# A change to a kernel

A Trainium2 kernel in raw Bass. Each change is traced through the code before it is run; then its result is given, and at the end why.

## The inputs

From the reference program:

~~~python
D_MODEL = 1024
BATCH = 1
SEQ = 256
DEPTH = 2
N_MIXERS = 4
RMS_EPS = 1e-6
HEAD_DIM = 64
N_BUCKETS = 32
MAX_DISTANCE = 1024
N_BIAS_HEADS = D_MODEL // HEAD_DIM
POOL_WINDOWS = (2, 4, 8, 16)
N_POOL_GROUPS = len(POOL_WINDOWS)
POOL_GROUP = D_MODEL // N_POOL_GROUPS
DIL_PAIRS = ((128, 1), (512, 4), (2048, 16))
DIL_HEADS = D_MODEL // HEAD_DIM
DIFF_HEADS = D_MODEL // (2 * HEAD_DIM)
Q_BLOCK = 128
GQA_Q_HEADS = D_MODEL // HEAD_DIM
GQA_KV_HEADS = 4
GQA_WINDOW = 128
D_FF = 7 * D_MODEL // 2
N_EXPERTS = 8
TOP_K = 2
kernel_name = "hybrid_interleaved_encoder"
_drawn_inputs = setup_inputs
def setup_inputs(seed: int = 0) -> dict:
    key = jax.random.key(seed)
    ks = jax.random.split(key, 24)
    f32 = jnp.float32
    def nrm(k, shape, scale):
        return jax.random.normal(k, shape, f32) * scale
    n_a = len(range(0, DEPTH, N_MIXERS))
    n_b = len(range(1, DEPTH, N_MIXERS))
    n_c = len(range(2, DEPTH, N_MIXERS))
    n_d = len(range(3, DEPTH, N_MIXERS))
    n_f = len(range(0, DEPTH, 2))
    n_m = len(range(1, DEPTH, 2))
    D = D_MODEL
    n_dil = len(DIL_PAIRS)
    gqa_cols = (GQA_Q_HEADS + 2 * GQA_KV_HEADS) * HEAD_DIM
    return {
        "x": nrm(ks[0], (BATCH, SEQ, D), 1.0),
        "rel_bias": nrm(ks[1], (N_BUCKETS, N_BIAS_HEADS), 0.5),
        "norm_mix": 1.0 + nrm(ks[2], (DEPTH, D), 0.1),
        "norm_ffn": 1.0 + nrm(ks[3], (DEPTH, D), 0.1),
        "norm_final": 1.0 + nrm(ks[4], (D,), 0.1),
        "a_w_in": nrm(ks[5], (n_a, D, D), D ** -0.5),
        "a_w_group": nrm(ks[6], (n_a, N_POOL_GROUPS, POOL_GROUP, POOL_GROUP), POOL_GROUP ** -0.5),
        "a_scale": 1.0 + nrm(ks[7], (n_a, D), 0.1),
        "a_w_out": nrm(ks[8], (n_a, D, D), D ** -0.5),
        "b_w_in": nrm(ks[9], (n_b, D, n_dil * 3 * DIL_HEADS * HEAD_DIM), D ** -0.5),
        "b_w_out": nrm(ks[10], (n_b, DIL_HEADS * HEAD_DIM, D), (DIL_HEADS * HEAD_DIM) ** -0.5),
        "c_w_in": nrm(ks[11], (n_c, D, 3 * D), D ** -0.5),
        "c_lambda": nrm(ks[12], (n_c, 4, HEAD_DIM), 0.1),
        "c_subln": 1.0 + nrm(ks[13], (n_c, 2 * HEAD_DIM), 0.1),
        "c_w_out": nrm(ks[14], (n_c, D, D), D ** -0.5),
        "d_w_in": nrm(ks[15], (n_d, D, gqa_cols), D ** -0.5),
        "d_sink": nrm(ks[16], (n_d, GQA_Q_HEADS), 1.0),
        "d_w_out": nrm(ks[17], (n_d, GQA_Q_HEADS * HEAD_DIM, D), (GQA_Q_HEADS * HEAD_DIM) ** -0.5),
        "f_w_gate_up": nrm(ks[18], (n_f, D, 2 * D_FF), D ** -0.5),
        "f_w_down": nrm(ks[19], (n_f, D_FF, D), D_FF ** -0.5),
        "m_router": nrm(ks[20], (n_m, D, N_EXPERTS), D ** -0.5),
        "m_w_gate_up": nrm(ks[21], (n_m, N_EXPERTS, D, 2 * D_FF), D ** -0.5),
        "m_w_down": nrm(ks[22], (n_m, N_EXPERTS, D_FF, D), D_FF ** -0.5),
    }
def setup_inputs(seed=0):
    import zlib
    import numpy as np
    out = dict(_drawn_inputs(seed))
    spreads = {}
    factors = {}
    for name, (base, spread) in spreads.items():
        noise = np.random.default_rng([zlib.crc32(name.encode()), seed]).standard_normal(out[name].shape)
        drawn = base * np.exp(spread * noise) if base else spread * noise
        out[name] = __import__('jax').numpy.asarray(drawn.astype(out[name].dtype))
    for name, factor in factors.items():
        out[name] = (out[name] * factor).astype(out[name].dtype)
    return out
~~~

## The kernel

This version passes the check below. Parts that the changes do not touch are left out, as marked.

~~~python
import functools
from contextlib import ExitStack
import concourse.bass as bass
from concourse import mybir
P = 128
RAW = 9
HI = 4
CUT = 3
OVER_RAW = 7
MORE = 2
D = 1024
S = 256
NT = S // P
KD = D // P
FF = 3584
KF = FF // P
SLABS = FF // 512
# ... lines 18 to 23 stand in the diff
LOW = 4
OVER = 4
ITEMS = E + OVER
EPS = 1e-6
SHIFT = 1000.0
BIG = 1.0e30
# ... lines 30 to 38 left out
T_FFN = 9
DOWN = 4 * SLABS
DT = KF // 4
FFN_TILES = DOWN + 2 * DT
T_ATT = T_FFN + FFN_TILES
HALF_TILES = 20
# ... lines 45 to 56 left out
def after(i):
    return i + 1 if isinstance(i, int) else (i[0], i[1], i[2] + 1)
def encoder(nc, x_in, rel_bias, gains_t, norm_ffn, norm_final, a_w_in, a_w_group, a_scale, a_w_out,
            b_w_in, b_w_out, f_w_gate_up, f_w_down, m_router, m_w_gate_up, m_w_down,
            c_ident, c_pool, c_bucket, c_band, c_class, c_tri, c_iota, c_tab, c_dump, out):
    with ExitStack() as ctx:
        sem = lambda name: ctx.enter_context(nc.semaphore(name))
        psum = lambda name: ctx.enter_context(nc.psum_tensor(name, [P, 512], F32))
        arena_bytes = (nc.sbuf_usable_end - nc.sbuf_base - 64) // 64 * 64
        arena = ctx.enter_context(nc.sbuf_tensor("arena", [P, arena_bytes // 4], F32))
        top = [nc.sbuf_base - arena_bytes]
        limit = nc.sbuf_base
        def place(name, shape, dt, parts=P):
            n = 4
            for s in shape:
                n *= s
            t = nc.alloc_sbuf_tensor_at(name, [parts] + list(shape), dt, offset=top[0])
            top[0] += (n + 31) // 32 * 32
            assert top[0] <= limit, (name, top[0] - limit)
            return t
        at_raw = top[0]
        raw = place("raw", [RAW, 2048], F32)
        top[0] = at_raw
# ... lines 80 to 84 left out
        end_gain, top[0] = top[0], at_gain
        biasrev = place("biasrev", [2, 2, 2, S], F32)
        assert top[0] <= end_gain
        top[0] = end_gain
        gainT = place("gainT", [4, KD], F32)
        at_xT = top[0]
        xTh = place("xTh", [KD, S], F32R)
# ... lines 92 to 98 stand in the diff
        router = place("router", [KD, E], F32)
        routg = place("routg", [KD, E], F32)
        rdiag = place("rdiag", [NT, P], F32)
# ... lines 102 to 110 stand in the diff
        at_hn = top[0]
# ... lines 112 to 118 stand in the diff
        mixTh = place("mixTh", [KD, S], F32R)
        mixTl = place("mixTl", [KD, S], F32R)
        yTh = place("yTh", [KD, S], F32R)
        yTl = place("yTl", [KD, S], F32R)
# ... lines 123 to 125 left out
        top[0] = phase
        dTh = place("dTh", [KF, NT, P], F32R)
        dTl = place("dTl", [KF, NT, P], F32R)
        dsilu = place("dsilu", [NT, 512], F32)
        dh = place("dh", [NT, 512], F32)
        top[0] = phase
# ... lines 132 to 141 stand in the diff
        top[0] = at_more
        wlo_more = place("wlo_more", [MORE, 2048], F32R)
        eTh = place("eTh", [KD, P], F32R)
        eTl = place("eTl", [KD, P], F32R)
        at_h = top[0]
        squares = place("squares", [NT, D], F32)
        top[0] = at_h
# ... lines 149 to 166 left out
        end_moe, top[0] = top[0], at_y
        y_out = place("y_out", [D], F32)
        e_tok = place("e_tok", [D], F32)
        top[0] = at_xT
        xT = place("xT", [KD, S], F32)
        top[0] = at_xT
# ... lines 173 to 181 left out
        top[0] = end_moe
        G, U, T, X, Y0, Y1, S0, S1 = (psum(n) for n in ("bG", "bU", "bT", "bX", "bY0", "bY1", "bS0", "bS1"))
# ... lines 184 to 193 left out
        hi_done, lo_done, tile_used = sem("hi_done"), sem("lo_done"), sem("tile_used")
# ... lines 195 to 198 left out
        tx_psum, tx_hi, tx_lo = sem("tx_psum"), sem("tx_hi"), sem("tx_lo")
        u_act, u_dve = sem("u_act"), sem("u_dve")
        mix_psum, mix_hi, mix_lo = sem("mix_psum"), sem("mix_hi"), sem("mix_lo")
        grp_psum, grp_hi, grp_lo = sem("grp_psum"), sem("grp_hi"), sem("grp_lo")
# ... lines 203 to 209 stand in the diff
        pT_psum, pT_sb = sem("pT_psum"), sem("pT_sb")
        pv_done, o_hi, o_lo = sem("pv_done"), sem("o_hi"), sem("o_lo")
        hn_scaled, sq_left, router_gained = sem("hn_scaled"), sem("sq_left"), sem("router_gained")
# ... lines 213 to 228 left out
        right_psum, left_gained = sem("right_psum"), sem("left_gained")
        C_IDENT, C_GAINT, C_BUCKET, C_RELB, C_POOL, C_SCALE, C_BAND, C_CLASS, C_TRI, C_IOTA, C_ROUTER, C_GAIN3, C_GAIN4, C_TAB, C_DUMP = range(15)
        CONST = [
# ... lines 232 to 238 stand in the diff
        ]
        def ffn_tile(gate_up, down, t):
            if t < DOWN:
# ... lines 242 to 261 left out
        def tile_source(t):
# ... lines 263 to 269 left out
            if t < T_MOE:
                half, s = divmod(t - T_ATT, HALF_TILES)
# ... lines 272 to 334 left out
        def backward(t, first, width):
            return bass.AP(t[:].tensor, first + 511, [[width, P], [-1, 512]])
        def wblk_backward(t, b, item=0):
            r, h = slots(t, item)
            low = backward(wlo, r * 2048 + b * 512, RAW * 2048) if r < RAW else backward(
                wlo_more, (r - RAW) * 2048 + b * 512, MORE * 2048)
            return backward(whi, h * 2048 + b * 512, HI * 2048), low
        def mm3(pe, dst, a, b, start, stop):
            pe.matmul(dst, a[0], b[0], start=start, stop=False)
            pe.matmul(dst, a[1], b[0], start=False, stop=False)
            return pe.matmul(dst, a[0], b[1], start=False, stop=stop)
        def tok(h, l, kb, tb):
            return h[:, kb, tb * P:tb * P + P], l[:, kb, tb * P:tb * P + P]
        sets = (G, U, Y0, Y1), (T, X, S0, S1)
        tbanks = T, X, S1
        def score_banks(p, odd):
            return ((Y0, Y1), (T, X))[odd] if p == 0 else ((G, U), (Y0, Y1))[odd]
        block = ctx.enter_context(nc.Block())
        @block.sync
        def _(sp):
# ... lines 355 to 371 left out
            def load_expert(t, n, e, by_half=False):
# ... lines 373 to 375 left out
                sp.wait_ge(tile_used, free_count(t_all, n))
# ... lines 377 to 389 left out
            def load_rev(c):
# ... lines 391 to 393 left out
                if c >= 2:
                    sp.wait_ge(bias_ready, 2 * (c - 1))
                for a in range(4):
                    src = bass.AP(toep_dram.tensor, 2 * c * 512 + a, [[4, 64], [512, 2], [1, S]])
                    sp.dma_start(biasrev[a % 2 * 64:a % 2 * 64 + 64, c % 2, a // 2], src).then_inc(rev_full[c % 2], 16)
            for t in range(1, T_MOE):
                load(t)
                for half in range(2):
                    t0 = T_ATT + half * HALF_TILES
# ... lines 403 to 424 left out
            with sp.Fori(0, OVER) as m:
                with sp.If(m < m_last):
                    sp.wait_ge(hn_out, 32)
                    sp.wait_ge(tile_used, count((m, 1, E), FFN_TILES, T_MOE))
# ... lines 429 to 434 left out
                    sp.nop()
            sp.wait_ge(out_ready[0], 1)
            store(sp, 0)
# ... lines 438 to 449 stand in the diff
                    pool.wait_ge(logit_done, h - 3)
                for qt in range(2):
# ... lines 452 to 464 stand in the diff
                sl = slice(h * 512, h * 512 + 512)
                for tb in range(NT):
                    nc.gpsimd.tensor_tensor(hn[:, tb, sl], x[:, tb, sl], gain[:, 0, sl], ALU.mult).then_inc(hn_done, 1)
# ... lines 468 to 474 left out
            for n in range(E - 1):
                pool.wait_ge(from_ready, n + 1)
                rows = slice(0, HALF_CAP if n % 2 == 0 else P)
                nc.gpsimd.indirect_dma_start(e_tok[rows], None, hn_dram,
                                             bass.IndirectOffsetOnAxis(from_rows[rows, 0:1], 0)).then_inc(e_full, 16)
# ... lines 480 to 482 left out
                for first in range(0, P, width):
                    pool.wait_ge(acc_done, summed)
                    to = slice(first, first + width)
                    nc.gpsimd.indirect_dma_start(acc_dram, bass.IndirectOffsetOnAxis(to_rows[0:width, 0:1], 0), y_out[to],
                                                 None, compute_op=ALU.add).then_inc(acc_done, 16)
# ... lines 488 to 492 left out
        def _(pe):
            def tile_ready(t, item=0):
                pe.wait_ge(lo_done, count(item, FFN_TILES, t + 1))
            def turn_x(n, kh):
# ... lines 497 to 500 left out
                for b, bank in ((0, G), (1, U)) if kh == 0 else ((2, T), (3, X)):
                    for kk in range(2):
                        for tb in range(NT):
# ... lines 504 to 510 stand in the diff
                    for tb in range(NT):
# ... lines 512 to 518 stand in the diff
                    if n < len(after):
                        after[n]()
            KH = [range(0, 4), range(4, 8)]
            def spare(count, rows, cols, bank=S1):
# ... lines 523 to 529 left out
            pe.wait_ge(tx_lo, 2)
# ... lines 531 to 536 left out
            mm.then_inc(tile_used, 1)
            pe.wait_ge(tx_lo, 4)
# ... lines 539 to 542 left out
            mm.then_inc(tile_used, 1)
            pe.wait_ge(c_in[C_BUCKET], 16)
            pe.wait_ge(c_in[C_RELB], 16)
            pe.matmul(S0[0:HEADS, :], relb[:], bucket[:], start=True, stop=True).then_inc(toep_psum, 1)
# ... lines 547 to 559 left out
            for g, bank in enumerate((G, U, Y0, Y1)):
# ... lines 561 to 567 left out
                mm.then_inc(*((tile_used, 1) if g == 3 else (grp_psum, 1)))
            pe.wait_ge(grp_lo, 2)
            dense(T_OUT, yTh, yTl, KH, (T, X), [lambda: pe.wait_ge(grp_lo, 4)])
            dense(T_OUT + 2, yTh, yTl, KH, (Y0, Y1), [lambda: turn_x(1, 0)])
            pe.wait_ge(tx_lo, 6)
# ... lines 573 to 578 left out
            for j in range(SLABS):
# ... lines 580 to 582 left out
                if j == 0:
                    dense(t, xTh, xTl, KH, (G, S0), [lambda: pe.wait_ge(tx_lo, 8)], amid=lambda: turn_x(1, 1))
# ... lines 585 to 593 left out
            for n in range(2):
                for qn, ks in enumerate(down):
# ... lines 596 to 605 left out
                    mm.then_inc(tile_used, 1)
                    if n == 0 and qn == 0:
                        turn_hidden(SLABS - 1, NT, lambda tb: dh[:, tb], NT * SLABS)
                    if n == 1 and qn == DT - 2:
                        turn_x(2, 0)
            pe.wait_ge(tx_lo, 10)
# ... lines 612 to 617 stand in the diff
                t0 = T_ATT + half * HALF_TILES
                def scores(p):
                    pair = half * 4 + p
                    if p == 0:
                        slab_read(9 * half + 7)
                    else:
                        pe.wait_ge(logit_done, 2 * pair)
# ... lines 625 to 637 stand in the diff
                    for b in blocks:
                        mm = mm3(pe, backward(((G, U), (Y0, Y1))[n][tb], 0, 512), tok(oTh, oTl, b, tb), wblk_backward(t0 + 18 + n, b),
                                 start=b == 0, stop=b == 3)
                    return mm
                for s in range(9):
                    n = half * 9 + s
                    banks = sets[s % 2]
                    if s >= 2:
                        slab_read(n - 2)
                    if n == 1:
# ... lines 648 to 655 stand in the diff
                        for cb in range(4):
                            if n == 0 and kh == 0 and cb == 2:
                                turn_x(2, 1)
                            if half == 1 and s == 0 and kh == 0 and cb == 2:
                                pe.wait_ge(x_sum, 6)
                            if n == 0 and kh == 1 and cb == 2:
# ... lines 662 to 668 stand in the diff
                                h_, l_ = wblk(t0 + 2 * s + kh, b)
                                mm = mm3(pe, banks[cb][:, 0:S], (h_[:, cb * P:cb * P + P], l_[:, cb * P:cb * P + P]),
                                         (xTh[:, kb], xTl[:, kb]), start=kb == 0, stop=kb == KD - 1)
                        mm.then_inc(tile_used, 1)
                        if n == 0 and kh == 0:
# ... lines 674 to 679 stand in the diff
                        if qt == 0:
# ... lines 681 to 695 stand in the diff
                    for kt in range(NT):
                        for odd in range(2):
                            h, r = 2 * p + odd, odd * HD
# ... lines 699 to 710 stand in the diff
                project(1, 0, range(3))
                pe.wait_ge(o_lo, 4 * half + 4)
                project(0, 0, [3])
                project(0, 1, [3]).then_inc(tile_used, 1)
# ... lines 715 to 717 left out
                project(1, 0, [3]).then_inc(tile_used, 1)
# ... lines 719 to 741 left out
            pe.matmul(Y1[:, 2 * E:4 * E], tri[:, 1], chosen, start=True, stop=True).then_inc(rank_psum, 1)
            def gather(rows):
                for r, bank in enumerate((G, U, T, X)):
                    for kk in range(2):
                        kb = 2 * r + kk
# ... lines 747 to 758 left out
            def turn_tokens(n):
                width = HALF_CAP if n % 2 == 0 else P
                pe.wait_ge(e_full, 16 * n + 16)
                for b, bank in enumerate((G, U)):
                    for kk in range(4):
                        kb = 4 * b + kk
# ... lines 765 to 845 left out
            def half_item(n, k, amid=lambda g: None, late=lambda: None, by_half=False, before_down=lambda: None):
# ... lines 847 to 858 left out
                def turn(j):
# ... lines 860 to 864 left out
                    for part, rows in enumerate((gate_rows(j), up_rows(j))):
                        for c in range(4):
                            to = slice(part * 256 + c * HALF_CAP, part * 256 + (c + 1) * HALF_CAP)
# ... lines 868 to 899 left out
            def ahead_of(n):
                def amid(g):
# ... lines 902 to 942 left out
        def _(act):
# ... lines 944 to 946 left out
            def copy(dst, src, s, scale=1.0):
                return nc.scalar.activation(dst, src, ACT.Copy, scale=scale).then_inc(s, 1)
# ... lines 949 to 956 left out
            def cut_x(n, kh):
                for b, bank in ((0, G), (1, U)) if kh == 0 else ((2, T), (3, X)):
                    act.wait_ge(tx_psum, 4 * n + b + 1)
                    for kk in range(2):
                        kb = 2 * b + kk
                        last = nc.scalar.activation(xTh[:, kb], bank[:, kk * S:kk * S + S], ACT.Copy,
                                                    scale=gainT[:, n, kb:kb + 1])
# ... lines 964 to 974 left out
            for b in range(4):
                act.wait_ge(first_full[b], 16)
                sl = slice(b * 512, b * 512 + 512)
                nc.scalar.activation(whi[:, 0, sl], raw[:, 0, sl], ACT.Copy).then_inc(*((first_hi, 1) if b < 3 else (hi_done, 1)))
# ... lines 979 to 984 left out
            for n in range(2):
                ahead(2 * n)
                act.wait_ge(tile_used, 2 * n + 2)
# ... lines 988 to 998 left out
            for g, bank in enumerate((G, U, Y0, Y1)):
                if g < 3:
                    act.wait_ge(grp_psum, g + 1)
                else:
                    act.wait_ge(tile_used, T_GROUP + 1)
                for db in range(2):
                    last = nc.scalar.activation(yTh[:, 2 * g + db, :], bank[:, db * S:db * S + S], ACT.Copy,
                                                scale=scaleT[:, 2 * g + db:2 * g + db + 1])
# ... lines 1007 to 1016 left out
            for j in range(SLABS):
                t = T_FFN + 4 * j
                ahead(t)
                for tb in range(NT):
                    act.wait_ge(tile_used, t + 2)
# ... lines 1022 to 1042 left out
            act.wait_ge(rstd_done, 3)
            for half in range(2):
                t0 = T_ATT + half * HALF_TILES
# ... lines 1046 to 1053 stand in the diff
                    if s == 8:
                        exps(0)
# ... lines 1056 to 1064 stand in the diff
                for p in range(HH // 2):
                    pair = half * 4 + p
                    for unit in range(4):
                        n = 4 * pair + unit
# ... lines 1069 to 1075 stand in the diff
                    if p == HH // 2 - 1:
                        ahead(t0 + 17)
                    act.wait_ge(pv_done, pair + 1)
                    copy(oTh[:, p], S0[:, 0:S], o_hi)
                if half == 1:
                    act.wait_ge(bias_ready, HEADS)
                    load_const((C_GAIN3, C_GAIN4))
                    act.wait_ge(pv_done, 2 * (HH // 2))
# ... lines 1084 to 1125 left out
            def y_scaled(n, summed, h):
                act.wait_ge(tile_used, count(n, FFN_TILES, T_MOE + FFN_TILES))
# ... lines 1128 to 1130 left out
            def y_left(n, tiles=FFN_TILES):
                act.wait_ge(tile_used, count(n, FFN_TILES, T_MOE + tiles))
                copy(yh[:, 0:512], Y0[:], y_hi)
            def y_right(n):
                act.wait_ge(tile_used, count(n, FFN_TILES, T_MOE + FFN_TILES))
                copy(y_out[:, 512:D], Y1[:], y_hi)
            def last_tile_hi(t, n):
                r, h = slots(t, n)
                act.wait_ge(tile_used, used_count(t, n, HI))
                for b in range(4):
                    act.wait_ge(*((last_full[b], 16) if b < 3 else full_count(t, n)))
                    sl = slice(b * 512, b * 512 + 512)
                    nc.scalar.activation(whi[:, h, sl], raw_of(r)[:, sl], ACT.Copy).then_inc(last_hi if b < 3 else hi_done, 1)
# ... lines 1144 to 1308 left out
        def _(dve):
            links, sums = [0], [0]
            def link(ins):
                links[0] += 1
                ins.then_inc(chain, 1)
                dve.wait_ge(chain, links[0])
            def stats(n, between=lambda: None):
                link(nc.vector.tensor_tensor_reduce((hn, squares)[n >= 3][:, 0], x[:, 0], x[:, 0], 1.0, 0.0, ALU.mult, ALU.add,
                                                    accum_out=ss[:, 0:1]))
# ... lines 1318 to 1325 left out
            def cut_x(n, kh):
                for b, bank in ((0, G), (1, U)) if kh == 0 else ((2, T), (3, X)):
                    dve.wait_ge(tx_hi, 4 * n + b + 1)
                    for kk in range(2):
                        kb = 2 * b + kk
# ... lines 1331 to 1355 left out
            for n in range(2):
                ahead(2 * n)
                dve.wait_ge(tile_used, 2 * n + 2)
                nc.vector.tensor_scalar(u[:, 1, n * 512:n * 512 + 512], ((U, Y1)[n])[:], rstd[:, 1:2], None,
                                        ALU.mult).then_inc(u_dve, 1)
# ... lines 1361 to 1374 left out
            dve.wait_ge(tile_used, T_OUT + 2)
# ... lines 1376 to 1378 left out
            dve.wait_ge(tile_used, T_FFN)
# ... lines 1380 to 1383 left out
            for j in range(SLABS):
# ... lines 1385 to 1393 left out
                dve.wait_ge(tile_used, t + 4)
                for tb in range(NT):
# ... lines 1396 to 1398 left out
                    nc.vector.scalar_tensor_tensor(dh[:, tb], (U, S1)[tb][:], rstd[:, tb:tb + 1], dsilu[:, tb],
                                                   ALU.mult, ALU.mult).then_inc(h_ready, 1)
                ahead(t + 3)
            for t in range(DOWN, FFN_TILES):
# ... lines 1403 to 1409 left out
                if t == DOWN + DT - 1:
                    dve.wait_ge(tile_used, T_FFN + DOWN + DT)
# ... lines 1412 to 1414 left out
            dve.wait_ge(tile_used, T_ATT)
# ... lines 1416 to 1418 left out
            for tb in range(NT):
                last = nc.vector.tensor_scalar(rdiag[:, tb], ident[:], rstd[:, tb:tb + 1], None, ALU.mult)
            last.then_inc(rdiag_done, 1)
            ahead(T_ATT - 1)
            dve.wait_ge(c_in[C_ROUTER], 16)
            nc.vector.tensor_tensor(routg[:], router[:], bass.AP(gainT[:].tensor, 3 * KD, [[4 * KD, P], [1, KD], [0, E]]),
# ... lines 1425 to 1434 stand in the diff
                    if kind < 2:
                        dve.wait_ge(tile_used, t0 + 2 * s + 2)
                        for cb in range(4):
# ... lines 1438 to 1473 stand in the diff
                ahead(t0 + 17)
                cut_o(HH // 2 - 1)
                dve.wait_ge(tile_used, t0 + 19)
                add_x(0, (G, U))
                ahead(t0 + 18)
                dve.wait_ge(tile_used, t0 + 20)
# ... lines 1480 to 1487 left out
            nc.vector.scalar_tensor_tensor(ms, ss, 1.0 / D, small[:, 14:16], ALU.mult, ALU.add).then_inc(ms_done, 1)
            dve.wait_ge(std_done, 4)
            nc.vector.reciprocal(rstd, std).then_inc(rstd_done, 1)
# ... lines 1491 to 1515 left out
            nc.vector.tensor_tensor(chosen, first, second, ALU.add).then_inc(sel_ready, 1)
# ... lines 1517 to 1537 left out
            def gates_by_expert():
                nc.vector.tensor_tensor(fold[:], ident[:, 0:HALF_CAP], ident[:, HALF_CAP:P], ALU.add).then_inc(fold_ready, 1)
# ... lines 1540 to 1566 left out
            def tables_by_slot():
                at = lambda first: grid(route, first, 128, 0, 1)
                of = (grid(iota, P, 2 * P + 16, 0, 1), at(64), at(72), at(80), at(88))
# ... lines 1570 to 1572 left out
                to = (eid[:, 1:9], rank_item[:, 0, 0:E], rank_item[:, 1, 0:E], gate_item[:, 0, 0:E], gate_item[:, 1, 0:E])
# ... lines 1574 to 1655 left out
            def routed(n, summed, half):
                def amid(t):
# ... lines 1658 to 1799 left out
            def gained(h):
                sl = slice(h * 512, h * 512 + 512)
                nc.vector.tensor_tensor(hn[:, 1, sl], x[:, 1, sl], gain[:, 1, sl], ALU.mult).then_inc(left_gained, 1)
# ... lines 1803 to 1816 left out
            nc.vector.scalar_tensor_tensor(ms, ss, 1.0 / D, small[:, 14:16], ALU.mult, ALU.add).then_inc(ms_done, 1)
            dve.wait_ge(std_done, 5)
            nc.vector.reciprocal(rstd, std).then_inc(rstd_done, 1)
            dve.wait_ge(rstd_done, 5)
            dve.wait_ge(x_final, 2)
            nc.vector.scalar_tensor_tensor(hn[:, 0], x[:, 0], rstd[:, 0:1], gain[:, 1], ALU.mult,
                                           ALU.mult).then_inc(out_ready[0], 1)
def constants():
# ... lines 1825 to 1827 left out
    for g, w in enumerate((2, 4, 8, 16)):
# ... lines 1829 to 1831 left out
        pool[:, g] = inside / (hi - lo)[None].astype(np.float64) - (pos[:, None] == pos[None])
    rel = S - 1 - np.arange(512)
    n = np.abs(rel)
    big = 8 + (np.log(np.maximum(n, 1) / 8.0) / np.log(1024 / 8.0) * 8).astype(np.int32)
    b = np.where(rel > 0, 16, 0) + np.where(n < 8, n, np.minimum(big, 15))
# ... lines 1837 to 1844 stand in the diff
    tab = np.zeros((P, NT, E, 2), np.float32)
    tab[..., 0] = (np.arange(P)[:, None] + P * np.arange(NT)[None])[:, :, None]
    tab[..., 1] = 1.0
    spare_row = (S + np.arange(P)).astype(np.float32)
    return {"ident": np.eye(P, dtype=np.float32), "pool": pool, "bucket": bucket, "band": band,
# ... lines 1850 to 1861 left out
    data = {n: _np.ascontiguousarray(inputs[n]) for n in _INS}
# ... lines 1863 to 1872 left out
~~~

## The check

Each version is built for the chip and then run in the instruction-level simulator with its race detector on. The run must end, and the outputs must be finite and agree with the reference within bounds. A version can fail by a data race, a semaphore race, a deadlock, NaN or inf, wrong values, a read of memory that it has not written, or a refusal by the build. The simulator fills memory that was never written with NaN and refuses most reads of bytes that still belong to an earlier tile. The race detector takes semaphore waits and drains, with what follows from them, as order. Queue order serves between TensorE's matmuls and transposes, except in the row-tile case below; on another engine it does not order a compute instruction's write after an earlier compute instruction's read, whatever the distance. It also counts as data races, when nothing orders them, two engines on one PSUM bank and 32-partition quadrant, reads included; two matmuls from different row tiles of one tiling mode into one bank and quadrant; and two Pool instructions in which different Q7 cores both read or both write the same 16 partitions, the cores being counted from each operand's start partition. A wait on an engine's compute instruction covers its earlier compute instructions. Most reads of SBUF or PSUM bytes last written under another tensor's name are refused, padding included.

## Change 1, to the kernel above

~~~diff
--- before.py
+++ after.py
@@ -18,6 +18,7 @@
 HD = 64
 HEADS = 16
 HH = HEADS // 2
+WIDE = S + P
 E = 8
 CAP = 128
 HALF_CAP = 64
@@ -92,7 +93,7 @@
         xTl = place("xTl", [KD, S], F32R)
         ident = place("ident", [P], F32)
         band = place("band", [NT, S], F32)
-        classes = place("classes", [2, P], F32)
+        classes = place("classes", [P], F32)
         tri = place("tri", [2, P], F32)
         iota = place("iota", [2 * P + 16], F32)
         scaleT = place("scaleT", [KD], F32)
@@ -102,9 +103,10 @@
         rcols = place("rcols", [S], F32)
         small = place("small", [16], F32)
         ss, ms, std, rstd = (small[:, 2 * i:2 * i + 2] for i in range(4))
-        nmin = place("nmin", [2, 2], F32)
-        rsum = place("rsum", [2, 2], F32)
-        rinv = place("rinv", [2, 2], F32)
+        nmin = place("nmin", [4, 2], F32)
+        rsum = place("rsum", [4, 2], F32)
+        rinv = place("rinv", [4, 2], F32)
+        rstd_swapped = place("rstd_swapped", [2], F32)
         rank_item = place("rank_item", [NT, ITEMS], F32)
         gate_item = place("gate_item", [NT, ITEMS], F32)
         ids = place("ids", [16], I32)
@@ -112,7 +114,7 @@
         hn = place("hn", [NT, D], F32)
         phase = top[0]
         top[0] = at_hn
-        probsT = place("probsT", [2, 2, 512], F32)
+        probsT = place("probsT", [2, 2, WIDE], F32)
         top[0] = phase
         poolM = place("poolM", [NT, 4, S], F32)
         u = place("u", [NT, D], F32)
@@ -132,10 +134,15 @@
         q = place("q", [3, 4, S], F32)
         k = place("k", [3, 4, S], F32)
         v = place("v", [NT, 3, 512], F32)
-        logit = place("logit", [2, 2, 512], F32)
+        logit = place("logit", [4, 2, WIDE], F32)
+        at_o = top[0]
+        xwh = place("xwh", [KD, P], F32R)
+        xwl = place("xwl", [KD, P], F32R)
+        end_o, top[0] = top[0], at_o
         oTh = place("oTh", [4, S], F32R)
         oTl = place("oTl", [4, S], F32R)
-        bias = place("bias", [4, 2, 512], F32)
+        assert top[0] == end_o
+        bias = place("bias", [4, 2, WIDE], F32)
         top[0] = phase
         at_more = top[0]
         raw_more = place("raw_more", [MORE, 2048], F32)
@@ -203,7 +210,8 @@
         toep_psum, toep_sb, toep_out = sem("toep_psum"), sem("toep_sb"), sem("toep_out")
         silu_done, h_ready = sem("silu_done"), sem("h_ready")
         ht_psum, ht_hi, ht_lo = sem("ht_psum"), sem("ht_hi"), sem("ht_lo")
-        pj_act, pj_dve = sem("pj_act"), sem("pj_dve")
+        pj_act, pj_dve, pj_v = sem("pj_act"), sem("pj_dve"), sem("pj_v")
+        pool_step, swap_done, xw_ready = sem("pool_step"), sem("swap_done"), sem("xw_ready")
         rev_full = [sem("rev_full0"), sem("rev_full1")]
         bias_ready = sem("bias_ready")
         qk_done, logit_done, exp_done, prob_done = sem("qk_done"), sem("logit_done"), sem("exp_done"), sem("prob_done")
@@ -232,7 +240,7 @@
             (ident[:], c_ident), (gainT[:], gains_t), (bucket[:], c_bucket), (relb[:], rel_bias),
             (poolM[:], c_pool.rearrange("(t p) g s -> p t g s", p=P)), (scaleT[:], a_scale),
             (band[:], c_band.rearrange("(t p) s -> p t s", p=P)),
-            (classes[:], c_class.rearrange("c p s -> p c s")), (tri[:], c_tri.rearrange("c p s -> p c s")),
+            (classes[:], c_class), (tri[:], c_tri.rearrange("c p s -> p c s")),
             (iota[:], c_iota.partition_broadcast(P)), (router[:], m_router[0].rearrange("(k p) e -> p k e", p=P)),
             (gain[:, 0], norm_ffn[1].partition_broadcast(P)), (gain[:, 1], norm_final.partition_broadcast(P)),
             (tab_in[:].rearrange("p t e c -> p (t e c)"), c_tab), (dump[:], c_dump),
@@ -438,12 +446,24 @@
             sp.wait_ge(stored, 64)
         @block.gpsimd
         def _(pool):
+            steps = [0]
+            def alone(ins):
+                steps[0] += 1
+                ins.then_inc(pool_step, 1)
+                pool.wait_ge(pool_step, steps[0])
             nc.gpsimd.memset(mixTh[:, 0:4].bitcast(F32), 0.0).then_inc(spare_zero, 1)
             pool.wait_ge(c_in[C_BAND], 16)
             pool.wait_ge(c_in[C_CLASS], 16)
             per_part = 2 * 2 * 2 * S
             for h in range(HEADS):
                 c = h // 2
+                if h % HH == 0:
+                    pool.wait_ge(tx_lo, 12)
+                    pool.wait_ge(tile_used, T_ATT + h // HH * HALF_TILES)
+                    for to, of in ((xwh, xTh), (xwl, xTl)):
+                        nc.gpsimd.tensor_copy(to[:, :, 0:64], of[:, :, S - 64:S])
+                        last = nc.gpsimd.tensor_copy(to[:, :, 64:P], of[:, :, 0:64])
+                    last.then_inc(xw_ready, 1)
                 if h % 2 == 0:
                     pool.wait_ge(rev_full[c % 2], 64 * (c // 2 + 1))
                 if h >= 4:
@@ -452,13 +472,17 @@
                     base = ((c % 2 * 2 + qt) * 2 + h % 2) * S + S - 1
                     rev = lambda a0, na: bass.AP(biasrev[:].tensor, base - a0, [[per_part, P], [-1, na], [-4, 64]])
                     to = bias[:, h % 4, qt]
-                    nc.gpsimd.tensor_tensor(to[:, 0:S].rearrange("p (a m) -> p a m", a=4), rev(0, 4),
-                                            band[:, qt].rearrange("p (a m) -> p a m", a=4), ALU.add)
-                    for g in range(2):
-                        last = nc.gpsimd.tensor_tensor(
-                            to[:, S + g * P:S + g * P + P].rearrange("p (a m) -> p a m", a=2), rev(2 * qt, 2),
-                            classes[:, g].rearrange("p (a m) -> p a m", a=2), ALU.add)
+                    alone(nc.gpsimd.tensor_tensor(to[:, 0:S].rearrange("p (a m) -> p a m", a=4), rev(0, 4),
+                                                  band[:, qt].rearrange("p (a m) -> p a m", a=4), ALU.add))
+                    for a in range(2):
+                        rows = slice(64 * a, 64 * a + 64)
+                        own = bass.AP(biasrev[:].tensor, 64 * a * per_part + base - 2 * qt - a, [[per_part, 64], [0, 2], [-4, 64]])
+                        last = nc.gpsimd.tensor_tensor(to[rows, S:WIDE].rearrange("p (g m) -> p g m", g=2), own,
+                                                       classes[rows].rearrange("p (g m) -> p g m", g=2), ALU.add)
+                        if a == 0 or qt == 0:
+                            alone(last)
                 last.then_inc(bias_ready, 1)
+                pool.wait_ge(bias_ready, h + 1)
             pool.wait_ge(c_in[C_GAIN3], 16)
             for h in range(2):
                 pool.wait_ge(x_sum, 7 + h)
@@ -504,7 +528,9 @@
                             mm = pe.transpose(bank[:, kk * S + tb * P:kk * S + tb * P + P],
                                               x[:, tb, (2 * b + kk) * P:(2 * b + kk + 1) * P], ident[:])
                     mm.then_inc(tx_psum, 1)
-            def dense(t0, xh, xl, kbs, banks, after=(), amid=None):
+            def tok_turned(h, l, kb, tb):
+                return (h[:, kb, 64:64 + P], l[:, kb, 64:64 + P]) if tb == 0 else (xwh[:, kb], xwl[:, kb])
+            def dense(t0, xh, xl, kbs, banks, after=(), amid=None, rows=tok):
                 done = 0
                 for n, ks in enumerate(kbs):
                     tile_ready(t0 + n)
@@ -512,7 +538,7 @@
                         if amid is not None and n == 0 and tb == 1:
                             amid()
                         for b, kb in enumerate(ks):
-                            mm = mm3(pe, backward(banks[tb], 0, 512), tok(xh, xl, kb, tb), wblk_backward(t0 + n, b),
+                            mm = mm3(pe, backward(banks[tb], 0, 512), rows(xh, xl, kb, tb), wblk_backward(t0 + n, b),
                                      start=done + b == 0, stop=n == len(kbs) - 1 and b == len(ks) - 1)
                     done += len(ks)
                     mm.then_inc(tile_used, 1)
@@ -612,6 +638,8 @@
             def slab_read(n):
                 if n % 3 == 2:
                     pe.wait_ge(pj_act, n // 3 + 1)
+                    if n > 2:
+                        pe.wait_ge(pj_v, n // 3 - n // 9)
                 else:
                     pe.wait_ge(pj_dve, n - n // 3 + 1)
             for half in range(2):
@@ -625,13 +653,16 @@
                     if p == 1:
                         slab_read(9 * half + 8)
                     for qt in range(2):
-                        for g in range(3):
-                            cols = slice(0, S) if g == 0 else slice(qt * P, qt * P + P)
-                            to = slice(0, S) if g == 0 else slice(S + (g - 1) * P, S + g * P)
+                        for odd in range(2):
+                            r = odd * HD
+                            pe.matmul(score_banks(p, odd)[qt][:, 0:S], q[r:r + HD, 0, p, qt * P:qt * P + P],
+                                      k[r:r + HD, 0, p], start=True, stop=True)
+                        for j in range(2):
                             for odd in range(2):
-                                r = odd * HD
-                                mm = pe.matmul(score_banks(p, odd)[qt][:, to], q[r:r + HD, g, p, qt * P:qt * P + P],
-                                               k[r:r + HD, g, p, cols], start=True, stop=True)
+                                for a in range(2):
+                                    r, g, own = odd * HD, (1 + j, 2 - j)[a], slice(qt * P + 64 * a, qt * P + 64 * a + 64)
+                                    mm = pe.matmul(score_banks(p, odd)[qt][64 * a:64 * a + 64, S + 64 * j:S + 64 * j + 64],
+                                                   q[r:r + HD, g, p, own], k[r:r + HD, g, p, own], start=True, stop=True)
                     mm.then_inc(qk_done, 1)
                 def project(n, tb, blocks):
                     tile_ready(t0 + 18 + n)
@@ -648,8 +679,11 @@
                         pe.wait_ge(rcols_done, 1)
                     if half == 1 and s == 0:
                         pe.wait_ge(x_sum, 5)
+                    if s == 8:
+                        pe.wait_ge(xw_ready, half + 1)
                     if s % 3 == 2:
-                        dense(t0 + 2 * s, xTh, xTl, KH, banks, [lambda: scores(0)] if s == 8 else ())
+                        dense(t0 + 2 * s, xTh, xTl, KH, banks, [lambda: scores(0)] if s == 8 else (),
+                              rows=tok_turned if s == 8 else tok)
                         continue
                     for kh in range(2):
                         tile_ready(t0 + 2 * s + kh)
@@ -662,7 +696,10 @@
                                 pe.wait_ge(rdiag_done, 1)
                                 pe.wait_ge(c_in[C_TRI], 16)
                                 for tb in range(NT):
-                                    mm = pe.matmul(S1[:, tb * P:tb * P + P], tri[:, 1], rdiag[:, tb], start=True, stop=True)
+                                    pe.matmul(S1[:, tb * P:tb * P + P], tri[:, 1], rdiag[:, tb], start=True, stop=True)
+                                for a in range(2):
+                                    mm = pe.matmul(S1[64 * a:64 * a + 64, S:S + 2], ident[:, 64 - 64 * a:P - 64 * a], rstd,
+                                                   start=True, stop=True)
                                 mm.then_inc(rcols_psum, 1)
                             for b in range(4):
                                 kb = 4 * kh + b
@@ -674,6 +711,8 @@
                             pe.wait_ge(tx_lo, 12)
                 for p in range(HH // 2):
                     pair = half * 4 + p
+                    if p == 0:
+                        scores(1)
                     for unit in range(4):
                         odd, qt = divmod(unit, 2)
                         n = 4 * pair + unit
@@ -681,15 +720,14 @@
                             pe.wait_ge(prob_done, 2 * pair + odd + 1)
                         if n >= 3:
                             pe.wait_ge(pT_sb, n - 2)
-                        for c in range(4):
-                            mm = pe.transpose(tbanks[n % 3][:, c * P:c * P + P], logit[:, odd, qt, c * P:c * P + P], ident[:])
+                        for c in range(3):
+                            mm = pe.transpose(tbanks[n % 3][:, c * P:c * P + P], logit[:, (2 * p + odd) % 4, qt, c * P:c * P + P],
+                                              ident[:])
                         mm.then_inc(pT_psum, 1)
                         if p == HH // 2 - 1 and qt == 1:
                             if odd == 0:
                                 pe.wait_ge(o_lo, pair)
                             project(0, odd, range(3))
-                    if p == 0:
-                        scores(1)
                     pe.wait_ge(pT_sb, 4 * pair + 4)
                     if pair >= 1:
                         pe.wait_ge(o_lo, pair)
@@ -699,12 +737,12 @@
                             pe.matmul(S0[r:r + HD, 0:S].rearrange("p (a b) -> p a b", a=2), v[:, kt, 0, h * HD:h * HD + HD],
                                       probsT[:, odd, :, kt * P:kt * P + P], start=kt == 0, stop=False, skip_group_check=True)
                     for qt in range(2):
-                        for g in (1, 2):
+                        for a in range(2):
                             for odd in range(2):
                                 h, r = 2 * p + odd, odd * HD
-                                mm = pe.matmul(S0[r:r + HD, qt * P:qt * P + P], v[:, qt, g, h * HD:h * HD + HD],
-                                               probsT[:, odd, qt, S + (g - 1) * P:S + g * P], start=False,
-                                               stop=g == 2, skip_group_check=True)
+                                mm = pe.matmul(S0[r:r + HD, qt * P + 64 * a:qt * P + 64 * a + 64], v[:, qt, 1 + a, h * HD:h * HD + HD],
+                                               probsT[:, odd, qt, S + 64 * a:S + 64 * a + 64], start=False,
+                                               stop=True, skip_group_check=True)
                     mm.then_inc(pv_done, 1)
                     if p + 2 < HH // 2:
                         scores(p + 2)
@@ -1046,8 +1084,8 @@
                 def exps(h):
                     act.wait_ge(logit_done, half * HH + h + 1)
                     for qt in range(2):
-                        last = nc.scalar.activation(logit[:, h % 2, qt], logit[:, h % 2, qt], ACT.Exp, scale=-1.0,
-                                                    bias=nmin[:, h % 2, qt:qt + 1], accum_out=rsum[:, h % 2, qt:qt + 1])
+                        last = nc.scalar.activation(logit[:, h % 4, qt], logit[:, h % 4, qt], ACT.Exp, scale=-1.0,
+                                                    bias=nmin[:, h % 4, qt:qt + 1], accum_out=rsum[:, h % 4, qt:qt + 1])
                     last.then_inc(exp_done, 1)
                 for s in range(9):
                     ahead(t0 + 2 * s)
@@ -1056,9 +1094,15 @@
                         exps(1)
                     if s % 3 == 2:
                         act.wait_ge(tile_used, t0 + 2 * s + 2)
-                        for tb in range(NT):
-                            last = nc.scalar.activation(v[:, tb, s // 3], sets[s % 2][tb][:], ACT.Copy,
-                                                        scale=rstd[:, tb:tb + 1])
+                        if s == 2:
+                            for tb in range(NT):
+                                last = nc.scalar.activation(v[:, tb, 0], sets[s % 2][tb][:], ACT.Copy, scale=rstd[:, tb:tb + 1])
+                        else:
+                            if s == 8:
+                                act.wait_ge(swap_done, 1)
+                            for a, rows in enumerate((slice(0, 64), slice(64, P))):
+                                to, by = (v[rows, 0, 1 + a], rstd[rows, 0:1]) if s == 5 else (v[rows, a, 2 - a], rstd_swapped[rows, a:a + 1])
+                                last = nc.scalar.activation(to, sets[s % 2][0][rows, :], ACT.Copy, scale=by)
                         last.then_inc(pj_act, 1)
                     if s < 8:
                         ahead(t0 + 2 * s + 1)
@@ -1069,7 +1113,7 @@
                         act.wait_ge(pT_psum, n + 1)
                         if unit == 0 and pair >= 1:
                             act.wait_ge(pv_done, pair)
-                        copy(probsT[:, unit // 2, unit % 2], tbanks[n % 3][:], pT_sb)
+                        copy(probsT[:, unit // 2, unit % 2], tbanks[n % 3][:, 0:WIDE], pT_sb)
                     if p + 1 < HH // 2:
                         exps(2 * p + 2)
                         exps(2 * p + 3)
@@ -1425,10 +1469,19 @@
                                     ALU.mult).then_inc(router_gained, 1)
             for half in range(2):
                 t0 = T_ATT + half * HALF_TILES
+                def values(s):
+                    dve.wait_ge(tile_used, t0 + 2 * s + 2)
+                    if s == 8:
+                        dve.wait_ge(swap_done, 1)
+                    for a, rows in enumerate((slice(0, 64), slice(64, P))):
+                        to, by = (v[rows, 1, 1 + a], rstd[rows, 1:2]) if s == 5 else (v[rows, 1 - a, 2 - a], rstd_swapped[rows, 1 - a:2 - a])
+                        last = nc.vector.tensor_scalar(to, sets[s % 2][1][rows, :], by, None, ALU.mult)
+                    last.then_inc(pj_v, 1)
                 for s in range(9):
                     g, kind = divmod(s, 3)
                     if half == 0 and s == 0:
                         dve.wait_ge(rcols_psum, 1)
+                        nc.vector.tensor_copy(rstd_swapped[:], S1[:, S:S + 2]).then_inc(swap_done, 1)
                         nc.vector.tensor_copy(rcols[:], S1[:, 0:S]).then_inc(rcols_done, 1)
                         dve.wait_ge(rcols_done, 1)
                     ahead(t0 + 2 * s)
@@ -1438,36 +1491,39 @@
                             last = nc.vector.scalar_tensor_tensor((q, k)[kind][:, g, cb], sets[s % 2][cb][:, 0:S],
                                                                   (-0.125, 1.0)[kind], rcols[:], ALU.mult, ALU.mult)
                         last.then_inc(pj_dve, 1)
+                    if s == 5:
+                        values(s)
                     if s < 8:
                         ahead(t0 + 2 * s + 1)
                 def logits(h):
                     head = half * HH + h
                     dve.wait_ge(qk_done, head // 2 + 1)
                     dve.wait_ge(bias_ready, head + 1)
-                    if h >= 2:
-                        dve.wait_ge(pT_psum, 2 * head - 2)
+                    if h >= 4:
+                        dve.wait_ge(pT_psum, 2 * head - 6)
                     for qt in range(2):
                         last = nc.vector.tensor_tensor_reduce(
-                            logit[:, h % 2, qt], score_banks(h // 2, h % 2)[qt][:], bias[:, h % 4, qt], 1.0, 3.0e38,
-                            ALU.add, ALU.min, accum_out=nmin[:, h % 2, qt:qt + 1])
+                            logit[:, h % 4, qt], score_banks(h // 2, h % 2)[qt][:, 0:WIDE], bias[:, h % 4, qt], 1.0, 3.0e38,
+                            ALU.add, ALU.min, accum_out=nmin[:, h % 4, qt:qt + 1])
                     last.then_inc(logit_done, 1)
                 def norm_probs(h):
                     dve.wait_ge(exp_done, half * HH + h + 1)
-                    link(nc.vector.reciprocal(rinv[:, h % 2], rsum[:, h % 2]))
+                    link(nc.vector.reciprocal(rinv[:, h % 4], rsum[:, h % 4]))
                     for qt in range(2):
-                        last = nc.vector.tensor_scalar(logit[:, h % 2, qt], logit[:, h % 2, qt],
-                                                       rinv[:, h % 2, qt:qt + 1], None, ALU.mult)
+                        last = nc.vector.tensor_scalar(logit[:, h % 4, qt], logit[:, h % 4, qt],
+                                                       rinv[:, h % 4, qt:qt + 1], None, ALU.mult)
                     last.then_inc(prob_done, 1)
                 def cut_o(p):
                     dve.wait_ge(o_hi, half * 4 + p + 1)
                     lo(oTl[:, p], S0[:, 0:S], oTh[:, p], o_lo)
                 logits(0)
                 logits(1)
+                values(8)
                 for p in range(HH // 2):
                     norm_probs(2 * p)
+                    norm_probs(2 * p + 1)
                     if p >= 1:
                         cut_o(p - 1)
-                    norm_probs(2 * p + 1)
                     if p + 1 < HH // 2:
                         logits(2 * p + 2)
                         logits(2 * p + 3)
@@ -1837,8 +1893,9 @@
     bucket = (np.arange(32)[:, None] == b[None]).astype(np.float32)
     d = pos[None] - pos[:, None]
     band = np.where(np.abs(d) <= 64, 0.0, BIG).astype(np.float32)
-    same = d[:P, :P]
-    classes = np.stack([np.where(same % m == 0, 0.0, BIG) for m in (4, 16)]).astype(np.float32)
+    m = np.arange(64)
+    apart = np.where((m[:, None] - m[None]) % 4 == 0, 0.0, BIG)
+    classes = np.block([[np.zeros((64, 64)), apart], [apart, np.zeros((64, 64))]]).astype(np.float32)
     tri = np.stack([np.arange(P)[:, None] < np.arange(P)[None], np.ones((P, P))]).astype(np.float32)
     slots = np.where(np.arange(P) < CAP, np.arange(P) + SHIFT, -1.0)
     iota = np.concatenate([slots, np.arange(8), np.arange(P) % HALF_CAP + SHIFT, RANK_OF_SLOT]).astype(np.float32)
~~~

### Trace

1. The diff, hunk by hunk.
- WIDE = 384; `classes` becomes [P].
- nmin/rsum/rinv get 4 slots; `rstd_swapped` is added.
- `probsT` and `bias` are WIDE; `logit` is [4, 2, WIDE]; `xwh`/`xwl` overlay `oTh`/`oTl`.
- Semaphores pj_v, pool_step, swap_done, xw_ready are added; the constant source changes.
- Pool: `alone`, the turned copies, half-partition bias adds.
- PE: `tok_turned`, `rows=`, pj_v in `slab_read`, 64-column score tiles, the rstd swap matmuls in S1, scores(1) moved before the units, 3 transposes, PV by 64-query halves.
- ACT: exps on h % 4, v writes split by half, 384-wide copies.
- DVE: the swap copy, `values`, h % 4 slots, cut_o after both norm_probs.
- constants: a new classes matrix.

2. Space. From phase: q, k and v take 12288 bytes each, ending at 36864. `logit` 4·2·384·4 = 12288 ends at 49152. xwh + xwl = 8192 ends at 57344, as oTh + oTl do, so `assert top[0] == end_o` holds. `bias` 12288 ends at 69632. The old layout was 36864 + 8192 + 8192 + 16384 = 69632, the same. The nmin family pads to 32 bytes before and after. `classes` gives back 512 bytes and `rstd_swapped` takes 32. probsT is 6144 bytes inside hn's 8192.

3. Is the mask still the same function? `rev` steps −1 per block and −4 within it, so index 64a+m is position 4m+a, and each 64-block is one residue mod 4. Dilation 4 allows exactly the own block; dilation 16 allows (m−m')%4 == 0 there. Scores use g = (1+j, 2−j)[a]: a=0 gives groups 1, 2 and a=1 gives 2, 1. `classes` has rows [0, apart] and [apart, 0], which matches. Dropped columns all carried BIG, hence probability 0. The bias `own` offset base−2qt−a equals the old rev(2qt, 2) at block a. Its partition offset is 64·a·2048, and per_part is 2048.

4. Are v's partitions right? PV for half a contracts v[:, qt, 1+a] with probsT rows 0:64 (j=0) and 64:128 (j=1). Needed: v[0:64, qt, 1] = g1 half 0; v[64:, qt, 1] = g2 half 0; v[0:64, qt, 2] = g2 half 1; v[64:, qt, 2] = g1 half 1.
At s=5, ACT writes v[rows, 0, 1+a] from T and DVE writes v[rows, 1, 1+a] from X, which gives the g1 entries.
At s=8, G holds tokens 64..191 and U holds 192..255, then 0..63. ACT writes v[0:64, 0, 2] (tokens 64..127) and v[64:, 1, 1] (128..191). DVE writes v[0:64, 1, 2] (192..255) and v[64:, 0, 1] (0..63). All four g2 entries agree.

5. Scales at s=8. `ident[:, 64 - 64 * a:P - 64 * a]` gives S1 row i = rstd[(i+64)%128]. ACT uses column a: tokens 64..127 take rstd[64:, 0], and 128..191 take rstd[0:64, 1]. DVE uses column 1−a: 192..255 take rstd[64:, 1], and 0..63 take rstd[0:64, 0]. Correct. PE reads rstd behind rdiag_done, which follows it on DVE. DVE reads S1 behind rcols_psum, with swap_done before rcols_done on the same engine; PE's `rcols_done` wait at n == 1 therefore covers both reads before S1 is rewritten.

6. Pool cores. Operands starting at partition 64 shift the core mapping, and the Trainium skill (GPSIMD engine reference) says consecutive Pool instructions are no barrier between cores. Trip h=0: the full add is `alone`; qt=0 halves a=0 and a=1 are alone; the qt=1 full add and a=0 are alone; a=1 increments bias_ready and `pool.wait_ge(bias_ready, h + 1)` follows. pool_step gains 5 per head, one waited value each. The four tensor_copy ops span 128 partitions, with aligned cores. Every shifted instruction stands isolated.

7. xwh lifetime. h=0 waits tx_lo 12 and tile_used T_ATT, so the dTl bytes beneath are finished. h=8 waits tile_used T_ATT+20, which follows project's last reads of oTh/oTl. Both 64-column halves are written before xw_ready; PE waits half+1 at s=8. ACT writes oTh only after pv_done, hence after that dense, and DVE writes oTl after o_hi. The F32R to F32R tensor_copy on Pool changes no value here, since xTh and xTl were already written as F32R; the Trainium skill does not say anything against the dtype.

8. Could Pool's new waits make a cycle? xw_ready(1) needs tile_used T_ATT and tx_lo 12, both reached before PE's wait at s=8. xw_ready(2) needs heads 0..7 biased, the last waiting logit_done 4, and half 0's tiles. sp's load_rev(6) waits bias_ready 10, now behind T_ATT+20; that would block if issued before tile T_ATT+19 is loaded. The call sites (403-424) are left out, though the loop is keyed on t0 per half. load_rev(7) needs bias_ready 12, so logit_done 8, all from half 0. No printed line closes a cycle.

9. slab_read. pj_v rises at s=5 and s=8. n=5 gives 1, n=8 gives 2, n=11 gives 3−1 = 2, n=14 gives 3, n=17 gives 5−1 = 4. All match what the slab has produced. v is disjoint between ACT and DVE by slot or partition half, and they read different banks (T/X, then G/U).

10. scores(1) moved up. It waits logit_done 2 (half 1: 10) and slab_read(8). DVE runs logits(0), logits(1), values(8); values(8) needs tile_used t0+18, already given by PE. Then norm(0), norm(1), and logits(2) with qk_done from scores(1). ACT's exps(2) follows its unit copies. At p=3, PE waits o_lo `pair` before project; DVE reaches cut_o(2) after norm(6), norm(7), whose exps ran in ACT's p=2 trip. No cycle.

11. PSUM tiles. Within one scores call a bank sees one row tile: p=0 odd 0 has Y0/Y1, odd 1 has T/X; later odd 0 has G/U, odd 1 has Y0/Y1. Y0's change of row tile from p=0 to p=1 is behind logit_done. The 64×64 outputs at partition 64a with K at r are legal tile positions. Each start clears bits only (the Trainium skill's PSUM page), so scores stored earlier in the bank survive. All 384 columns on all partitions are written before the DVE read.

12. PV accumulation. kt=0 starts both 64-partition halves, kt=1 adds, then each (qt, a) 64-column block is added once. Nothing restarts a quadrant in between.

13. Slot reuse. logits(h≥4) waits pT_psum 2·head−6, exactly head−4's two transposes (head 4: 2; head 15: 24). DVE's own earlier reads of that slot and of rinv lie before a later `link` wait. nmin's old reader is behind exp_done; rsum's old reader is before logit_done. Half 1's first logits follow PE's transposes through qk_done. probsT reuse keeps the pv_done wait.

14. The forecast is a pass. The riskiest new access is Pool's shifted half-partition adds, closed by `alone` and the bias_ready wait; next comes the xwh overlay, closed by tile_used and xw_ready. What remains is the unseen placement of load_rev against Pool's T_ATT+20 wait.

Verdict before the run: it passes the check (chance of passing: 78 in 100).

### Result

The version passed the check. It also gave the right result on a Trainium2 chip.

## Why change 1 passed

A near version failed with a data race:

~~~text
RaceCondition: Serialization hazard (Pool instruction with Q7 core 4 reading SBUF partitions 64-79 then Pool instruction with Q7 core 0 reading SBUF partitions 64-79): the earlier instruction is Pool instruction #11 and engine Pool is only synchronized with Pool instructions through #5 when the current instruction issues; two Q7 cores both reading, or both writing, the same 16 SBUF partitions at the same time can corrupt data and hang the Pool engine (seen on trn2 hardware). Make the Pool engine wait for the earlier instruction's completion before it issues the current one.
Earlier instruction:
[cut]
~~~

From that version to this one:

~~~diff
--- before.py
+++ after.py
@@ -212,5 +212,5 @@
         ht_psum, ht_hi, ht_lo = sem("ht_psum"), sem("ht_hi"), sem("ht_lo")
         pj_act, pj_dve, pj_v = sem("pj_act"), sem("pj_dve"), sem("pj_v")
-        swap_done, xw_ready = sem("swap_done"), sem("xw_ready")
+        pool_step, swap_done, xw_ready = sem("pool_step"), sem("swap_done"), sem("xw_ready")
         rev_full = [sem("rev_full0"), sem("rev_full1")]
         bias_ready = sem("bias_ready")
@@ -447,4 +447,9 @@
         @block.gpsimd
         def _(pool):
+            steps = [0]
+            def alone(ins):
+                steps[0] += 1
+                ins.then_inc(pool_step, 1)
+                pool.wait_ge(pool_step, steps[0])
             nc.gpsimd.memset(mixTh[:, 0:4].bitcast(F32), 0.0).then_inc(spare_zero, 1)
             pool.wait_ge(c_in[C_BAND], 16)
@@ -468,6 +473,6 @@
                     rev = lambda a0, na: bass.AP(biasrev[:].tensor, base - a0, [[per_part, P], [-1, na], [-4, 64]])
                     to = bias[:, h % 4, qt]
-                    nc.gpsimd.tensor_tensor(to[:, 0:S].rearrange("p (a m) -> p a m", a=4), rev(0, 4),
-                                            band[:, qt].rearrange("p (a m) -> p a m", a=4), ALU.add)
+                    alone(nc.gpsimd.tensor_tensor(to[:, 0:S].rearrange("p (a m) -> p a m", a=4), rev(0, 4),
+                                                  band[:, qt].rearrange("p (a m) -> p a m", a=4), ALU.add))
                     for a in range(2):
                         rows = slice(64 * a, 64 * a + 64)
@@ -475,5 +480,8 @@
                         last = nc.gpsimd.tensor_tensor(to[rows, S:WIDE].rearrange("p (g m) -> p g m", g=2), own,
                                                        classes[rows].rearrange("p (g m) -> p g m", g=2), ALU.add)
+                        if a == 0 or qt == 0:
+                            alone(last)
                 last.then_inc(bias_ready, 1)
+                pool.wait_ge(bias_ready, h + 1)
             pool.wait_ge(c_in[C_GAIN3], 16)
             for h in range(2):
~~~

The new half-partition bias adds on Pool were the riskiest spot. For a = 1 the operands `own`, `classes[rows]` and `to[rows, S:WIDE]` start at partition 64, so Q7 core 0 works on partitions 64-79. In a full-width instruction core 4 serves those partitions.

The deciding rule comes from the check and the message: two Pool instructions in which different Q7 cores both read, or both write, the same 16 partitions need a completion wait or an explicit drain between them. The GPSIMD page adds that consecutive Pool instructions are no barrier between cores. The message reports this hazard as seen on trn2 hardware.

Here `alone(...)` puts a `pool_step` increment and wait after the full-width add and after each half, except the a = 1 half of qt = 1. That one is covered by `last.then_inc(bias_ready, 1)` and `pool.wait_ge(bias_ready, h + 1)`, so the next head's full-width work cannot overlap it.

The near version has the same adds without `alone` and without that last wait. It failed with core 4 and then core 0 both reading partitions 64-79. The pair's source lines are not printed. The earlier one is likely the full-width add and the later one the a = 1 half-add: an a = 0 half stops at partition 63, so core 4 has no share of 64-79 in it.

The trace in hindsight. The forecast was right. Step 6 decided it: it saw that a start at partition 64 shifts the cores, counted 5 `pool_step` increments per head (3 for qt = 0, 2 for qt = 1), and closed the remaining half with the `bias_ready` wait. Step 8 rested on left-out lines for where `load_rev(6)` and `load_rev(7)` are issued against Pool's wait for `T_ATT` + 20. The run ended in the simulator and on the chip, so that doubt about a hang is settled. Step 7 left open whether Pool may copy F32R with `tensor_copy`; the build and the right result on the chip settle that for this kernel.

To carry over. When a Pool compute instruction is changed to start at a partition other than 0, list the Pool instructions before and after it, including those of the next loop trip, and check that a completion wait or an explicit drain separates each pair in which different Q7 cores both read, or both write, the same 16 partitions.
